# A change to a kernel

A Trainium2 kernel in raw Bass. Each change is traced through the code before it is run; then its result is given, and at the end why.

## The inputs

From the reference program:

~~~python
D_MODEL = 1024
BATCH = 1
SEQ = 256
DEPTH = 1
CHUNK = 64
ATT_HEADS = 8
HEAD_DIM = 64
ATT_WIDTH = ATT_HEADS * HEAD_DIM
LRU_WIDTH = D_MODEL - ATT_WIDTH
LRU_BLOCKS = 8
LRU_BLOCK_DIM = LRU_WIDTH // LRU_BLOCKS
CONV_WIDTH = 4
LRU_C = 8.0
Q_BLOCK = 128
N_GROUPS = 4
EXPERTS_PER_GROUP = 8
TOP_K_INNER = 2
D_EXPERT = 256
RMS_EPS = 1e-6
IN_SIZES = (ATT_WIDTH, ATT_WIDTH, ATT_WIDTH, ATT_HEADS, LRU_WIDTH, LRU_WIDTH)
IN_COLS = sum(IN_SIZES)
DEPTH_2 = 4
N_MIXERS = 3
D_FF = 2816
NORM_EPS = 1e-6
HALF_STEP = 0.5
ML_HEADS = 4
ML_DQK = D_MODEL // 8
ML_DV = D_MODEL // 4
ML_CHUNK = 64
ML_CONV = 4
ML_GATE_CAP = 15.0
ML_IN = 2 * ML_HEADS * ML_DQK + 2 * ML_HEADS * ML_DV + 2 * ML_HEADS
RW_HEAD = 64
RW_HEADS = D_MODEL // RW_HEAD
RW_LORA_W = 64
RW_LORA_A = 64
RW_LORA_G = 128
RW_LN_EPS = 64e-5
RT_HEADS = 4
RT_DK = D_MODEL // RT_HEADS
RT_DV = 2 * RT_DK
RT_CHUNK = 128
RT_ROPE_BASE = 10000.0
RT_IN = 2 * RT_HEADS * RT_DK + 2 * RT_HEADS * RT_DV
F32 = jnp.float32
def setup_inputs(seed=0):
    out = dict(first_inputs(seed))
    for name, value in second_inputs(seed + 1).items():
        if name != "x":
            out[name + "_2"] = value
    return out
def setup_inputs(seed=0):
    import zlib
    import numpy as np
    out = dict(_drawn_inputs(seed))
    spreads = {}
    factors = {'b_a': 8.0, 'b_x': 4.278, 'b_group': 2.821}
    for name, (base, spread) in spreads.items():
        noise = np.random.default_rng([zlib.crc32(name.encode()), seed]).standard_normal(out[name].shape)
        drawn = base * np.exp(spread * noise) if base else spread * noise
        out[name] = jnp.asarray(drawn.astype(out[name].dtype))
    for name, factor in factors.items():
        out[name] = (out[name] * factor).astype(out[name].dtype)
    return out
~~~

## The kernel

This version passes the check below. Parts that the changes do not touch are left out, as marked.

~~~python
from contextlib import ExitStack
import concourse.bass as bass
import numpy as np
from concourse import mybir
F32, F32R, I32 = mybir.dt.float32, mybir.dt.float32r, mybir.dt.int32
ACT, ALU = mybir.ActivationFunctionType, mybir.AluOpType
AX = mybir.AxisListType.X
P, T, D = 128, 256, 1024
KT, TT = D // P, T // P
RING, BANKS = 3, 4
PW = 256
EPS = 1e-6
# ... lines 13 to 16 left out
GROUPS, PER_GROUP = 4, 8
# ... lines 18 to 22 left out
RW_HEADS, RW_N, RW_CHUNK = 16, 64, 64
VEC = {}
# ... lines 25 to 28 left out
    VEC[_name] = (_at, _rows)
    _at += _rows
VEC_ROWS = _at
VEC_TILES = -(-VEC_ROWS // P)
# ... lines 33 to 40 left out
CON_COLS = _at
# ... lines 42 to 74 left out
class Counts:
# ... lines 76 to 81 left out
        self.lows = 0
# ... lines 83 to 90 left out
        self.end = "load"
        self.times = 1.0
        self.late = []
        self.home = 0
    @property
    def quarter(self):
        return 4 * self.x if self.end in ("plain", "norm") else 4 * (self.x - 1)
    def crossed(self):
        if self.end in ("plain", "norm"):
            self.x += 1
            self.sums += 1
        if self.end == "norm":
            self.adds += 1
            self.gain += 1
        self.x_stats += 1
        self.end = "ready"
    def norm(self, low=True):
        self.norms += 1
        self.lows += low
    def ends(self, kind, times=1.0, home=0):
        self.end, self.times, self.late, self.home = kind, times, [self.p - 2, self.p - 1], home
# ... lines 112 to 119 left out
def block_kernel(nc, d, out, consts, decays):
    ctx = ExitStack()
    with ctx:
        def sem(name):
            return ctx.enter_context(nc.semaphore(name))
# ... lines 125 to 131 left out
        X = sb("X", [P, TT, D])
        act_at = top[0]
        act_both = sb("act_both", [P, KT, 2 * T], F32R)
        act_hi, act_lo = act_both[:, :, 0:T], act_both[:, :, T:2 * T]
# ... lines 136 to 138 left out
        w_hi = sb("w_hi", [P, RING, KT * PW], F32R)
        w_lo = sb("w_lo", [P, RING, KT * PW], F32R)
        gain_offset = [top[0]]
        gain = sb("gain", [P, D])
        vecs = sb("vecs", [P, VEC_TILES * P])
        con = sb("con", [P, CON_COLS])
# ... lines 145 to 148 left out
        ssq = sb("ssq", [P, 8])
        msq = sb("msq", [P, 4])
        rstd = sb("rstd", [P, 4])
# ... lines 152 to 154 left out
        scratch = sb("scratch", [P, TT, D])
        silu_out = sb("silu_out", [P, 2, 2 * T])
        gated = sb("gated", [P, 2, 2 * T])
        diag = gated[:, 0, 0:TT * P].rearrange("p (t c) -> p t c", t=TT)
        work0 = top[0]
        assert work0 < nc.sbuf_usable_end
        def layout(prefix, *specs, at=None):
            a = work0 if at is None else at
            made = []
            for name, shape, *dt in specs:
                made.append(nc.alloc_sbuf_tensor_at(f"{prefix}_{name}", shape, dt[0] if dt else F32, offset=a))
# ... lines 166 to 169 left out
        def home_of(at):
            if at not in homes:
                homes[at] = [nc.alloc_sbuf_tensor_at(f"home_{part}{at}", [P, KT * PW], F32R, offset=work0 + at + j * KT * PW * 4)
                             for j, part in enumerate(("hi", "lo"))]
            return homes[at]
        bank = [ctx.enter_context(nc.psum_tensor(f"bank{i}", [P, 512], F32)) for i in range(BANKS)]
        acc = [ctx.enter_context(nc.psum_tensor(f"acc{i}", [P, 512], F32)) for i in range(BANKS)]
        raw_loaded = [sem(f"raw_loaded{i}") for i in range(RING)]
        hi_made = sem("hi_made")
        lo_made = sem("lo_made")
        tensor_done = sem("tensor_done")
        evacuated = [sem(f"evacuated{i}") for i in range(BANKS)]
        acc_done = sem("acc_done")
# ... lines 183 to 189 stand in the diff
        diag_ready = sem("diag_ready")
        turned = sem("turned")
        norm_hi = sem("norm_hi")
        normed = sem("normed")
        first_turned = sem("first_turned")
# ... lines 195 to 202 left out
        ident_loaded, consts_loaded = sem("ident_loaded"), sem("consts_loaded")
        cleared = sem("cleared")
        mix_loaded, mix_turned, mix_ready = sem("mix_loaded"), sem("mix_turned"), sem("mix_ready")
# ... lines 206 to 211 left out
        class Order:
            def __init__(self, eng, name):
                self.eng, self.sem, self.n = eng, order[name], 0
            def __call__(self, ins):
                self.n += 1
                ins.then_inc(self.sem, 1)
                self.eng.wait_ge(self.sem, self.n)
# ... lines 219 to 224 left out
        ident = C("ident")
        def sp_panel(sp, p, slot, views):
            if not isinstance(p, int) or p >= RING:
                sp.wait_ge(lo_made, p - (RING - 1))
# ... lines 229 to 236 left out
        def act_split(act, slot, loads, used, size=KT * PW, rows=P):
            act.wait_ge(raw_loaded[slot], 16 * loads)
            if used is not None:
                act.wait_ge(tensor_done, used)
            act.activation(w_hi[0:rows, slot, 0:size], raw[0:rows, slot, 0:size], ACT.Copy).then_inc(hi_made, 1)
        def dve_split(dve, p, slot, size=KT * PW, rows=P):
            dve.wait_ge(hi_made, p + 1)
            dve.tensor_tensor(w_lo[0:rows, slot, 0:size], raw[0:rows, slot, 0:size],
                              w_hi[0:rows, slot, 0:size].bitcast(F32), ALU.subtract).then_inc(lo_made, 1)
# ... lines 246 to 259 left out
        def wait_evacuated(eng, n):
            eng.wait_ge(evacuated[n % BANKS], n // BANKS + 1)
# ... lines 262 to 265 left out
        def pe_columns_T(pe, b, slot, hi=act_hi, lo=act_lo, wait=None):
# ... lines 267 to 285 left out
        def pe_columns_tok(pe, b, slot, hi=act_hi, lo=act_lo):
            for t in range(TT):
                for k in range(KT):
                    w, tok = slice(k * PW, k * PW + PW), slice(t * P, t * P + P)
# ... lines 290 to 292 left out
        def pe_narrow_half(pe, n, t, a, cols, wait=None):
            for k in range(KT):
                if wait:
                    wait(k)
                tok = slice(t * P, t * P + P)
# ... lines 298 to 306 left out
        def pe_rows(pe, slot, k0, start, hi=mix_hi, lo=mix_lo):
            for k in range(2):
                for t in range(TT):
                    for half in range(2):
                        w, tok = slice(k * D + half * 512, k * D + half * 512 + 512), slice(t * P, t * P + P)
# ... lines 312 to 314 left out
        def pe_last_rows(pe, panels, ready):
            for t in range(TT):
                tok = slice(t * P, t * P + P)
# ... lines 318 to 320 left out
                for k in range(2):
                    for half in range(2):
                        w = slice(k * D + half * 512, k * D + half * 512 + 512)
                        last = split_product(pe, acc[2 * t + half][:, :], hi[:, k0 + k, tok], lo[:, k0 + k, tok],
                                             w_hi[:, slot, w], w_lo[:, slot, w], False, False)
# ... lines 326 to 330 left out
                for half in range(2):
                    for k in range(2):
                        w = slice(k * D + half * 512, k * D + half * 512 + 512)
                        last = split_product(pe, acc[2 * t + half][:, :], hi[:, k0 + k, tok], lo[:, k0 + k, tok],
                                             w_hi[:, slot, w], w_lo[:, slot, w], False, k == 1)
                    last.then_inc(tensor_done if t == half == 1 else acc_done, 1)
        def pe_project(pe, c, panels, columns, first=0, **more):
            for j in range(first, panels):
                p, n = c.p + j, c.n + j
                pe.wait_ge(lo_made, p + 1)
# ... lines 341 to 351 stand in the diff
            def acc_sum(q):
                if q < 3:
                    act.wait_ge(acc_done, 3 * c.sums + q + 1)
                else:
                    act.wait_ge(tensor_done, c.e)
                if q >= 2:
                    act.wait_ge(acc_summed, 4 * c.adds + q - 1)
                act.activation(silu_out[:, q % 2, :], acc[q][:, :], ACT.Square,
                               scale=1.0 / (32.0 * c.times), accum_out=ssq[:, q:q + 1]).then_inc(acc_summed, 1)
            def x_sum(t):
                wait_x(act, c, t, 0)
                act.activation(scratch[:, t, 0:512], X[:, t, 0:512], ACT.Square, scale=1.0 / 32.0,
                               accum_out=ssq[:, 4 + 2 * t:5 + 2 * t]).then_inc(x_summed_act, 1)
            def spread(t):
                act.wait_ge(x_rstd, 2 * c.x_stats + t + 1)
                act.activation(diag[:, t, :], ident, ACT.Copy, scale=rstd[:, 2 + t:3 + t]).then_inc(diag_ready, 1)
            def high(t):
                for j in range(KT // 2):
                    act.wait_ge(turned, 8 * c.norms + 4 * t + j + 1)
                    for m in range(2):
                        k = 2 * j + m
                        last = act.activation(dst[:, k, t * P:t * P + P], turn_place(c, t, k), ACT.Copy,
                                              scale=vecs[:, g + k:g + k + 1])
                    last.then_inc(norm_hi, 1)
            def next_panel(i):
                for p in c.late[i:i + 1] if late else []:
                    if p + RING < TOTAL_PANELS:
                        act_split(act, (p + RING) % RING, loads(p + RING), c.e, *ODD.get(p + RING, ()))
            if norm:
                acc_sum(0)
                acc_sum(1)
            if home is not None:
                q = c.late[0] + RING
                act.wait_ge(raw_loaded[q % RING], 16 * loads(q))
# ... lines 386 to 394 stand in the diff
                spread(0)
            if norm:
                acc_sum(3)
            if c.end == "summed":
# ... lines 399 to 407 stand in the diff
                    next_panel(0)
# ... lines 409 to 424 stand in the diff
                    q, cols = 2 * t + half, slice(half * 512, half * 512 + 512)
                    dve.wait_ge(acc_summed, 4 * c.adds + q + 1)
                    dve.tensor_tensor(scratch[:, t, cols], acc[q][:, :], gain[:, cols], ALU.mult).then_inc(acc_scaled, 1)
            def add(t):
                if c.end == "norm":
                    dve.wait_ge(acc_rstd, 2 * c.adds + t + 1)
                    for half in range(2):
                        x, cols = X[:, t, half * 512:half * 512 + 512], slice(half * 512, half * 512 + 512)
                        dve.wait_ge(acc_scaled, 4 * c.adds + 2 * t + half + 1)
                        dve.scalar_tensor_tensor(x, scratch[:, t, cols], rstd[:, t:t + 1], x, ALU.mult,
                                                 ALU.add).then_inc(x_quarter, 1)
                elif c.end == "plain":
# ... lines 437 to 440 left out
                    for half in range(2):
                        x = X[:, t, half * 512:half * 512 + 512]
                        dve.tensor_tensor(x, x, acc[2 * t + half][:, :], ALU.add).then_inc(x_quarter, 1)
            def x_sum(t):
                if c.end != "summed":
                    wait_x(dve, c, t, 1)
                    dve_x_sum(dve, t)
            def lower(t):
                for j in range(KT // 2):
                    dve.wait_ge(norm_hi, 8 * c.norms + 4 * t + j + 1)
                    for m in range(2):
                        k, tok = 2 * j + m, slice(t * P, t * P + P)
                        last = dve.scalar_tensor_tensor(act_lo[:, k, tok], turn_place(c, t, k), vecs[:, g + k:g + k + 1],
                                                        act_hi[:, k, tok].bitcast(F32), ALU.mult, ALU.subtract)
                    last.then_inc(normed, 1)
            def next_panel(i):
                for p in c.late[i:i + 1] if late else []:
                    dve_ahead(dve, p)
            norm = c.end == "norm"
# ... lines 460 to 463 left out
            if norm and g is None:
                gained(1)
                add(1)
                c.crossed()
                return
            x_sum(0)
            if norm:
                gained(1)
                if g is not None and low:
                    lower(0)
# ... lines 474 to 481 stand in the diff
                    next_panel(0)
                else:
                    q = c.late[0] + RING
                    dve.wait_ge(hi_made, q + 1)
# ... lines 486 to 502 stand in the diff
                pool.tensor_tensor(rstd[:, out:out + 1], msq[:, out:out + 1], exponent[:, 0:1], ALU.pow).then_inc(ready, 1)
            for t in range(TT):
                if c.end == "norm":
                    pool.wait_ge(acc_summed, 4 * c.adds + 2 * t + 2)
                    rstd_of(2 * t, t, EPS / c.times ** 2, acc_rstd)
                    if not norm:
                        continue
                pool.wait_ge(x_summed_act, 2 * c.x_stats + t + 1)
                pool.wait_ge(x_summed_dve, 2 * c.x_stats + t + 1)
                rstd_of(4 + 2 * t, 2 + t, EPS, x_rstd)
            c.crossed()
# ... lines 514 to 519 stand in the diff
            pe.wait_ge(diag_ready, 2 * c.norms + t + 1)
            for k in range(KT):
                if k in (4, 6):
                    if t == 0:
                        pe_result_free(pe, c.n + k // 2)
                    elif low:
                        pe.wait_ge(normed, 8 * c.lows + k // 2 + 1)
                    else:
                        pe.wait_ge(norm_hi, 8 * c.norms + k // 2 + 1)
                last = pe.matmul(turn_place(c, t, k), X[:, t, k * P:k * P + P], diag[:, t, :], start=True, stop=True)
                if k % 2:
                    last.then_inc(turned, 1)
        def pe_cross(pe, c, low=True):
            for t in range(TT):
                pe_turn(pe, c, t, low)
            c.crossed()
            c.norm(low)
        def after_norm(pe, c, t):
            def wait(k):
                if k % 2 == 0:
                    pe.wait_ge(normed, 8 * (c.lows - 1) + 4 * t + k // 2 + 1)
            return wait
        def pe_half(pe, b, weights, t, wait=None):
            for k in range(KT):
                if wait:
                    wait(k)
                w, tok = slice(k * PW, k * PW + PW), slice(t * P, t * P + P)
                last = split_product(pe, bank[b][:, t * PW:t * PW + PW], act_hi[:, k, tok], act_lo[:, k, tok],
                                     weights[0][:, w], weights[1][:, w], k == 0, k == KT - 1)
            return last
        def pe_half_part(pe, b, weights, t, low):
            for k in range(KT):
                dst, w, tok = bank[b][:, t * PW:t * PW + PW], slice(k * PW, k * PW + PW), slice(t * P, t * P + P)
                if low:
                    pe.matmul(dst, act_hi[:, k, tok], weights[1][:, w], start=False, stop=k == KT - 1)
# ... lines 555 to 560 stand in the diff
            home = home if c.end == "norm" else None
            if home is not None:
                second = home_of(home)
            pe_turn(pe, c, 0)
            c.lows += 1
            pe_result_free(pe, n)
            pe.wait_ge(lo_made, p + 1)
            pe_half(pe, n % BANKS, first, 0, after_norm(pe, c, 0))
            if home is None:
                c.lows -= 1
                pe_turn(pe, c, 1)
                c.lows += 1
            pe_result_free(pe, n + 1)
            if home is None:
                pe.wait_ge(lo_made, p + 2)
                pe_half(pe, (n + 1) % BANKS, second, 0)
            else:
                pe.wait_ge(hi_made, p + 2)
                pe_half_part(pe, (n + 1) % BANKS, second, 0, False)
                c.lows -= 1
                pe_turn(pe, c, 1)
                c.lows += 1
                pe.wait_ge(lo_made, p + 2)
                pe_half_part(pe, (n + 1) % BANKS, second, 0, True)
            pe_half(pe, n % BANKS, first, 1, after_norm(pe, c, 1)).then_inc(tensor_done, 1)
            pe_half(pe, (n + 1) % BANKS, second, 1).then_inc(tensor_done, 1)
            c.lows -= 1
            c.crossed()
            c.norm()
        def pool_load_gain(pool, c, src):
            if c.gain:
                pool.wait_ge(x_quarter, 4 * c.x)
# ... lines 593 to 612 left out
        def pe_units(pe, c, units):
            p0, r0 = c.p, c.n
            def pair(p, off, u0, i, between=None):
                for j in range(2):
                    pe.wait_ge(lo_made, p + (j + 1))
# ... lines 618 to 630 left out
            def down(p, off, i2, u_mod, start):
                pe.wait_ge(lo_made, p + 1)
# ... lines 633 to 649 left out
            def ready(i):
                pe.wait_ge(lo_made, p0 + tail + i)
                pe.wait_ge(hidden_ready, c.hidden + units - 1 + i)
            pe_last_rows(pe, [((p0 + tail - 1 + i) % RING, mix_hi, mix_lo, 2 * ((units + i) % 2)) for i in range(2)], ready)
        def act_units(act, c, units):
            p0, r0, e0 = c.p, c.n, c.e
            def cross(u, h, j, i):
                for m in range(2):
                    r = r0 + 2 + 4 * (u - 1) + 2 * j + m
                    act.wait_ge(tensor_done, 10 * i + (e0 + 2 + 5 * (u - 1) + 2 * j + m + 1))
                    act.activation(scratch[:, h, (2 * j + m) * T:(2 * j + m + 1) * T], bank[r % BANKS][:, T:2 * T],
                                   ACT.Copy).then_inc(cross_copied, 1)
            def silu(u, h, i):
                act.wait_ge(gate_summed, 4 * i + (2 * c.silus + 2 * u))
                act.activation(silu_out[:, h, :], gated[:, h, :], ACT.Silu).then_inc(silu_ready, 1)
            def cast(u, h, i):
                act.wait_ge(product_made, 4 * i + (2 * c.silus + 2 * u))
                act.activation(mix_hi[:, 2 * h:2 * h + 2, :].rearrange("p a b -> p (a b)"), gated[:, h, :],
                               ACT.Copy).then_inc(hi_done, 1)
# ... lines 669 to 673 left out
            act.activation(silu_out[:, 0, :], bank[r0 % BANKS][:, :], ACT.Silu).then_inc(evacuated[r0 % BANKS], 1)
# ... lines 675 to 677 left out
            act.activation(mix_hi[:, 0:2, :].rearrange("p a b -> p (a b)"), acc[0][:, :], ACT.Copy).then_inc(hi_done, 1)
# ... lines 679 to 698 left out
        def dve_units(dve, c, units):
# ... lines 700 to 719 left out
            def low(h, u):
                dve.wait_ge(hi_done, u + (hi0 + 1))
                dve.tensor_tensor(mix_lo[:, 2 * h:2 * h + 2, :].rearrange("p a b -> p (a b)"), gated[:, h, :],
                                  mix_hi[:, 2 * h:2 * h + 2, :].rearrange("p a b -> p (a b)").bitcast(F32),
                                  ALU.subtract).then_inc(hidden_ready, 1)
# ... lines 725 to 731 left out
            dve.tensor_tensor(mix_lo[:, 0:2, :].rearrange("p a b -> p (a b)"), acc[0][:, :],
                              mix_hi[:, 0:2, :].rearrange("p a b -> p (a b)").bitcast(F32),
                              ALU.subtract).then_inc(hidden_ready, 1)
# ... lines 735 to 766 left out
        for name, (first, rows) in VEC.items():
# ... lines 768 to 788 left out
        (f_w,) = layout("setup_f", ("w", [P, KT, F_ROWS]), at=work0 + 8192)
        f_hi, f_lo = layout("setup_f2", ("hi", [P, KT, F_ROWS], F32R), ("lo", [P, KT, F_ROWS], F32R), at=work0 + 12288)
        f_loads = [(f_w[:, :, at:at + ATT_HEADS], d["w_in"][0].rearrange("(k p) c -> p k c", p=P)[:, :, 3 * ATT_W:3 * ATT_W + 8])
                   for at in (0, 64)]
        MIX_ROWS = VEC["mix_norm"][1]
# ... lines 794 to 813 stand in the diff
            def done(self, ins, key, rep=0):
                assert self.count == rep * self.size + self.at[key], (key, self.count)
                self.count += 1
                ins.then_inc(self.sem, 1)
            def wait(self, eng, key, rep=0):
                eng.wait_ge(self.sem, rep * self.size + self.at[key] + 1)
# ... lines 820 to 840 left out
        att_act = Steps("att_act", ["f_exp", "lam_exp", "f_ln", "lam_ln"] + [("gates", j) for j in range(4)]
                        + [("powers", j) for j in range(4)] + [("exp", h) for h in range(4)] + ["sqrt"]
                        + [("exp", 4), ("exp", 5), ("lru_high", 0), ("lru_high", 1), ("high", 0), ("high", 1), ("exp", 6),
                           ("exp", 7), ("high", 2), ("high", 3)])
# ... lines 845 to 852 left out
        def att_moved(c):
            c.p += 14; c.n += len(A_RES); c.e += len(A_EV) + 2
            c.ends("plain")
            c.late = []
        def sp_att(sp, c):
            w = d["w_in"][0].rearrange("(k p) c -> p k c", p=P)
# ... lines 859 to 865 stand in the diff
                    for dst, src in f_loads:
                        sp.dma_start(dst, src).then_inc(f_loaded, 16)
                sp_panel(sp, p, p % RING, [(col_view(p % RING), w[:, :, at:at + PW])])
            w = d["w_out"][0].rearrange("(j k p) c -> j p k c", p=P, k=2)
            for j, rows in enumerate(A_OUT):
                p = c.p + len(A_PANELS) + j
                sp_panel(sp, p, p % RING, [(row_view(p % RING), w[rows])])
        def pool_att(pool, c):
# ... lines 874 to 878 left out
            for first in (0, 64):
                pool.dma_start(b_rows[first:first + ATT_HEADS, :],
                               d["b_forget"][0].rearrange("(h a) -> h a", a=1)).then_inc(b_loaded, 16)
            pool.wait_ge(consts_loaded, 16)
            pool.wait_ge(x_rstd, 2)
            for odd, key in enumerate(("even", "odd")):
                rows = slice(0, ATT_HEADS) if odd else slice(64, 64 + ATT_HEADS)
                pick = ident[rows, (0 if odd else 64) + odd:(0 if odd else 64) + ATT_HEADS:2]
# ... lines 887 to 895 left out
            for odd, key in enumerate(("c_even", "c_odd")):
                rows = slice(0, ATT_HEADS) if odd else slice(64, 64 + ATT_HEADS)
                att_pool.done(pool.tensor_copy(kz[rows, odd::2, :], f_c[rows, :].unsqueeze(1).to_broadcast([ATT_HEADS, 4, T])),
                              key)
# ... lines 900 to 906 stand in the diff
                last = pe.transpose(acc[0][:, j * P:j * P + P], rows_in[:, j, :], ident)
            last.then_inc(vec_turned, 1)
            def result(*key):
                pe_result_free(pe, N[key])
                return bank[N[key] % BANKS]
            def done(last):
                last.then_inc(tensor_done, 1)
            def project(x, j):
                p = c.p + A_PAN[x, j]
                pe.wait_ge(lo_made, p + 1)
# ... lines 917 to 946 left out
            def out_rows(j):
                p = c.p + len(A_PANELS) + j
                pe.wait_ge(lo_made, p + 1)
# ... lines 950 to 992 left out
            def ready(i):
                pe.wait_ge(lo_made, c.p + 13 + i)
                for pair in (2 * i, 2 * i + 1):
                    wait_evacuated(pe, N["values", pair])
# ... lines 997 to 1008 stand in the diff
                return bank[N[key] % BANKS]
            def read(last, *key):
                last.then_inc(evacuated[N[key] % BANKS], 1)
            def copy(dst, src, **more):
                return act.activation(dst, src, ACT.Copy, **more)
            def projected(x, j):
                pair = got(x, j)[:, :].rearrange("p (m t) -> p m t", m=2)
                if x in "qk":
                    for h in range(2):
                        rows, heads = slice(64 * h, 64 * h + 64), slice(4 * j + h, 4 * j + 4, 2)
                        last = copy((qz if x == "q" else kz)[rows, heads, :], pair[rows], scale=0.125 if x == "q" else 1.0)
                elif x == "v":
                    last = copy(v_tok[:, :, j * PW:j * PW + PW], pair)
                elif x == "gate":
# ... lines 1023 to 1051 left out
            def high(pair):
                att_act.done(copy(mix_hi[:, pair, :], got("values", pair)[:, 0:T]), ("high", pair))
# ... lines 1054 to 1057 left out
            act.activation(f_hi[:, :, :], f_w[:, :, :], ACT.Copy).then_inc(f_high, 1)
# ... lines 1059 to 1066 left out
            act.wait_ge(consts_loaded, 16)
# ... lines 1068 to 1081 left out
            act.activation(narrow_hi[:, :, :], narrow[:, :, :], ACT.Copy).then_inc(narrow_high, 1)
# ... lines 1083 to 1105 left out
            high(0)
            high(1)
# ... lines 1108 to 1112 left out
            high(2)
            act_split(act, (c.p + 13) % RING, loads(c.p + 13), E["out", 0])
            turned_copy(6)
            turned_copy(7)
            high(3)
# ... lines 1118 to 1130 stand in the diff
            def ahead(x, j):
                q = c.p + A_PAN[x, j] + RING
                dve_split(dve, q, q % RING)
            def conv(pair):
                wait_evacuated(dve, N["rec", pair])
# ... lines 1136 to 1165 left out
            def low(pair):
                att_act.wait(dve, ("high", pair))
# ... lines 1168 to 1171 left out
            dve.tensor_tensor(f_lo[:, :, :], f_w[:, :, :], f_hi[:, :, :].bitcast(F32), ALU.subtract).then_inc(f_low, 1)
            dve.wait_ge(vec_turned, 1)
            dve.tensor_copy(vecs[:, MIX_ROWS:], acc[0][:, MIX_ROWS:VEC_TILES * P]).then_inc(vec_ready, 1)
# ... lines 1175 to 1199 left out
            dve.tensor_tensor(narrow_lo[:, :, :], narrow[:, :, :], narrow_hi[:, :, :].bitcast(F32),
                              ALU.subtract).then_inc(narrow_low, 1)
# ... lines 1202 to 1307 left out
        def sp_moe(sp, c):
# ... lines 1309 to 1311 left out
            sp.wait_ge(lo_made, MOE_PANEL)
            sp.wait_ge(order_known, 1)
            first = [sp.value_load(g_id[0:1, r:r + 1], min_val=0, max_val=GROUPS - 1) * PER_GROUP for r in range(GROUPS)]
            for (kind, u), p in MOE_PAN.items():
                at = (p - MOE_PANEL) % RAW_RING
                if p >= MOE_PANEL + RAW_RING:
                    sp.wait_ge(lo_made, p - (RAW_RING - 1))
# ... lines 1319 to 1321 left out
        def pe_moe(pe, c):
# ... lines 1323 to 1365 left out
            for j in range(4):
                b = result("share", j)
                for h in range(2):
                    e = 2 * j + h
                    for t in range(TT):
                        last = pe.matmul(b[:, h * T + t * P:h * T + t * P + P], combine[:, t, e:e + 1].to_broadcast([P, P]),
                                         ident, start=True, stop=True)
# ... lines 1373 to 1379 left out
            def columns(kind, u):
                p = MOE_PAN[kind, u]
                slot = p % RING
                pe.wait_ge(lo_made, p + 1)
# ... lines 1384 to 1397 left out
            def half_rows(u, half):
                p, e, r = MOE_PAN["D", u], u % PER_GROUP, u // PER_GROUP
                slot = p % RING
                if half == 0:
                    pe.wait_ge(lo_made, p + 1)
# ... lines 1403 to 1410 left out
            def rows(u):
                p = MOE_PAN["D", u]
                pe.wait_ge(lo_made, p + 1)
# ... lines 1414 to 1456 left out
        def act_moe(act, c):
# ... lines 1458 to 1464 left out
            def split(p, used):
# ... lines 1466 to 1471 left out
                act.activation(w_hi[:, p % RING, :], moe_slab(p), ACT.Copy).then_inc(hi_made, 1)
            def ahead(kind, u):
                split(MOE_PAN[kind, u] + RING, E[kind, u])
            def gather(r, half):
                b = got("gather", r, half)
                for j in range(4):
                    k = 4 * half + j
                    last = act.activation(moe_xhi[:, r - 1, k * P:k * P + P], b[:, j * P:j * P + P], ACT.Copy,
                                          scale=vecs[:, g + k:g + k + 1])
# ... lines 1481 to 1486 left out
            for i, ranks in enumerate(((0, 2), (2, 3))):
                b = got("back", i)
                act.activation(moe_back[:, ranks[0]:ranks[1], :].rearrange("p a t -> p (a t)"),
                               b[:, 0:(ranks[1] - ranks[0]) * T], ACT.Copy).then_inc(evacuated[N["back", i] % BANKS], 1)
            split(MOE_PANEL, c.e)
            for j in range(4):
                b = got("share", j)
                act.activation(share[:, 2 * j:2 * j + 2, :].rearrange("p a t -> p (a t)"), b[:, :],
                               ACT.Copy).then_inc(evacuated[N["share", j] % BANKS], 1)
            split(MOE_PANEL + 1, c.e)
            split(MOE_PANEL + 2, c.e)
            def hidden_hi(u):
                h = u % 2
                if u < DENSE:
                    wait_evacuated(act, N["U", u])
                    act.activation(mix_hi[:, 2 * h:2 * h + 2, :].rearrange("p a b -> p (a b)"), gated[:, h, :],
                                   ACT.Copy).then_inc(hi_done, 1)
                else:
                    got("T", u)
                    act.activation(mix_hi[:, 2 * h:2 * h + 2, 0:P], part[h][:, 0:2 * P].rearrange("p (a b) -> p a b", a=2),
                                   ACT.Copy).then_inc(hi_done, 1)
            def outputs(u):
                r = u // PER_GROUP - 1
                for half, kind in enumerate(("D0", "D")):
                    got(kind, u)
                    act.activation(moe_xhi[:, r, half * 512:half * 512 + 512], outs[half][:, :],
                                   ACT.Copy).then_inc(out_hi, 1)
# ... lines 1514 to 1523 left out
            for u in range(DENSE, EXPERTS):
# ... lines 1525 to 1528 left out
                act.activation(silu_out[:, u % 2, 0:PW], part[u % 2][:, 0:PW], ACT.Silu).then_inc(silu_made, 1)
# ... lines 1530 to 1539 left out
        def dve_moe(dve, c):
# ... lines 1541 to 1560 left out
            def split(p):
# ... lines 1562 to 1564 left out
                dve.wait_ge(hi_made, p + 1)
                dve.tensor_tensor(w_lo[:, p % RING, :], moe_slab(p), w_hi[:, p % RING, :].bitcast(F32),
                                  ALU.subtract).then_inc(lo_made, 1)
# ... lines 1568 to 1596 left out
            dve.tensor_tensor(e_all[:, :, :], inner[:, :, :], over(small[:, 2, :], TT, 8),
                              ALU.subtract).then_inc(router, 1)
# ... lines 1599 to 1655 left out
            def product(u):
# ... lines 1657 to 1665 left out
                else:
                    r, e = u // PER_GROUP - 1, u % PER_GROUP
                    dve.wait_ge(silu_made, u - DENSE + 1)
                    dve.scalar_tensor_tensor(gated[:, h, 0:PW], silu_out[:, h, 0:PW], weight[:, r, e:e + 1],
                                             part[h][:, PW:2 * PW], ALU.mult, ALU.mult).then_inc(product_ready, 1)
            def hidden_lo(u):
                h = u % 2
                dve.wait_ge(hi_done, hi0 + u + 1)
                if u < DENSE:
                    dve.tensor_tensor(mix_lo[:, 2 * h:2 * h + 2, :].rearrange("p a b -> p (a b)"), gated[:, h, :],
                                      mix_hi[:, 2 * h:2 * h + 2, :].rearrange("p a b -> p (a b)").bitcast(F32),
                                      ALU.subtract).then_inc(hidden_ready, 1)
                else:
                    dve.tensor_tensor(mix_lo[:, 2 * h:2 * h + 2, 0:P], part[h][:, 0:2 * P].rearrange("p (a b) -> p a b", a=2),
                                      mix_hi[:, 2 * h:2 * h + 2, 0:P].bitcast(F32), ALU.subtract).then_inc(hidden_ready, 1)
            def outputs(u):
                r = u // PER_GROUP - 1
                for half in range(2):
                    cols = slice(half * 512, half * 512 + 512)
                    dve.wait_ge(out_hi, 2 * r + half + 1)
                    dve.tensor_tensor(moe_xlo[:, r, cols], outs[half][:, :], moe_xhi[:, r, cols].bitcast(F32),
                                      ALU.subtract).then_inc(out_lo, 1)
# ... lines 1688 to 1731 left out
        def dve_final(dve, c):
            dve_cross(dve, c)
            dve.wait_ge(gain_loaded, 16 * (c.gain + 1))
            for t in range(TT):
                dve.wait_ge(x_rstd, 2 * (c.x_stats - 1) + t + 1)
                for half in range(2):
                    cols = slice(half * 512, half * 512 + 512)
                    dve.scalar_tensor_tensor(X[:, t, cols], X[:, t, cols], rstd[:, 2 + t:3 + t], gain[:, cols],
                                             ALU.mult, ALU.mult).then_inc(x_quarter, 1)
                dve.wait_ge(x_quarter, 4 * c.x + 2 * t + 2)
# ... lines 1742 to 1773 left out
        def pe_out_panels(pe, c, panels, ready, src):
            for j in range(panels - 2):
                pe.wait_ge(lo_made, c.p + j + 1)
# ... lines 1777 to 1903 left out
        def act_ml(act, c, r):
# ... lines 1905 to 1961 left out
            for h in range(4):
                b = got("num", h)
                for t in range(TT):
                    last = act.activation(ml_qk[:, 2 * h + t, :], b[:, t * T:t * T + T], ACT.Square,
                                          scale=ml_rd[:, t, h:h + 1], accum_out=ml_ss[:, t, h:h + 1])
                ml_act.done(last, f"squares{h}", r)
            ml_pool.wait(act, "rs", r)
            for h in range(2):
                for t in range(TT):
                    last = act.activation(scratch[:, t, h * ML_DV:(h + 1) * ML_DV], acc[h][:, t * T:t * T + T], ACT.Copy,
                                          scale=ml_rs[:, t, h:h + 1])
                ml_act.done(last, f"scaled{h}", r)
            projected("o", 2)
            def high(j):
                ml_dve.wait(act, f"out{j}", r)
                ml_act.done(act.activation(mix_hi[:, 2 * j:2 * j + 2, :], ml_o[:, 2 * j:2 * j + 2, :], ACT.Copy), f"high{j}", r)
# ... lines 1978 to 2217 left out
        def act_rt(act, c):
# ... lines 2219 to 2233 left out
            def squares(h):
                for t in range(TT):
                    act.wait_ge(tensor_done, E["y", h, t])
                    last = act.activation(silu_out[:, 0, :], rt_y(h, t)[:, :], ACT.Square,
                                          accum_out=rt_ss[:, 2 * h + t:2 * h + t + 1])
# ... lines 2239 to 2242 left out
            def high(h):
                rt_dve.wait(act, f"mixed{h}")
                for i in range(2):
                    hi, lo, k = rt_out(4 * h + 2 * i)
                    act.activation(hi[:, k:k + 2, :], rt_g[:, 4 * h + 2 * i:4 * h + 2 * i + 2, :],
                                   ACT.Copy).then_inc(hi_done, 1)
# ... lines 2249 to 2323 left out
                dve.wait_ge(tensor_done, E["S", h])
# ... lines 2325 to 2403 left out
        L, CHUNKS = RW_CHUNK, T // RW_CHUNK
# ... lines 2405 to 2422 left out
        RW_PAN = {"k": 0, "l1": 4, "l2": 5, "r": 6, "v": 10, "out": 14}
# ... lines 2424 to 2495 left out
        def pe_rw(pe, c):
# ... lines 2497 to 2503 left out
            def mix_ready(x):
# ... lines 2505 to 2572 left out
            for ch in range(CHUNKS):
                tok = slice(ch * L, ch * L + L)
# ... lines 2575 to 2660 left out
            def out_rows(j, t, halves=(0, 1)):
                p, tok = c.p + RW_PAN["out"] + j, slice(t * P, t * P + P)
# ... lines 2663 to 2688 left out
        def act_rw(act, c):
            late, p0 = c.late, c.p
# ... lines 2691 to 2698 left out
            def high(x, quarters=range(4)):
                i = RW_MIXES.index(x)
                if i >= 2 and 0 in quarters:
                    act.wait_ge(tensor_done, E[{"a": ("k", 3), "g": ("l1", "w"), "r": ("l1", "a"), "v": ("l1", "g")}[x]])
                for q in quarters:
                    act.wait_ge(rw_mixed, 4 * i + q + 1)
                    act.activation(rw_set(x)[0][:, 2 * q:2 * q + 2, :], rw_mix(x)[:, 2 * q:2 * q + 2, :],
                                   ACT.Copy).then_inc(rw_mhi, 1)
# ... lines 2707 to 2727 left out
            def second(x, dst, v):
# ... lines 2729 to 2851 left out
        def dve_rw(dve, c):
# ... lines 2853 to 2984 left out
            for ch in range(CHUNKS):
# ... lines 2986 to 2994 left out
                tok = slice(ch * L, ch * L + L)
# ... lines 2996 to 3014 left out
                    read(dve.tensor_tensor(yt, yt, x[:, :], ALU.add), "X", ch, l)
                    rw_dve.done(dve.tensor_tensor(eight(z), eight(acc[ch][:, :]), mask(f"level{l + 1}"), ALU.mult),
                                ("link", ch, l + 1))
            def spread(a, n):
                return a.unsqueeze(2).to_broadcast([P, n, RW_N])
# ... lines 3020 to 3035 left out
            def scale(*part):
# ... lines 3037 to 3039 left out
                rw_dve.done(dve.tensor_tensor(y, y, spread(rw_var[:, part[0], k0:k1], k1 - k0), ALU.mult), ("scale", *part))
            def out(*part):
                k0, k1 = rw_cols(part)
                ch = part[0]
                tok = slice(ch * L, ch * L + L)
# ... lines 3045 to 3055 left out
            def state(ch, half):
                cols = slice(256 * half, 256 * half + 256)
                new, old = rw_S[:, (ch + 1) % 2, cols], rw_S[:, ch % 2, cols]
                end = rw_end[:, 4 * half:4 * half + 4, ch:ch + 1].to_broadcast([P, 4, RW_N])
                dve.wait_ge(tensor_done, E["S", ch, half])
# ... lines 3061 to 3110 left out
            rw_pool.done(pool.tensor_tensor(norm, norm, exponent[:, 0:32], ALU.pow), "norm")
# ... lines 3112 to 3128 left out
                    rw_pool.done(pool.tensor_tensor(v, v, exponent[:, 0:k1 - k0], ALU.pow), ("rstd", *part))
# ... lines 3130 to 3140 left out
        at = 0
# ... lines 3142 to 3148 left out
        def _(sp):
# ... lines 3150 to 3160 left out
        def _(pool):
# ... lines 3162 to 3171 left out
        def _(act):
# ... lines 3173 to 3182 left out
        def _(dve):
# ... lines 3184 to 3193 left out
        def _(pe):
# ... lines 3195 to 3222 left out
~~~

## The check

Each version is built for the chip and then run in the instruction-level simulator with its race detector on. The run must end, and the outputs must be finite and agree with the reference within bounds. A version can fail by a data race, a semaphore race, a deadlock, NaN or inf, wrong values, a read of memory that it has not written, or a refusal by the build. The simulator fills memory that was never written with NaN and refuses most reads of bytes that still belong to an earlier tile. The race detector takes semaphore waits and drains, with what follows from them, as order. Queue order serves between TensorE's matmuls and transposes, except in the row-tile case below; on another engine it does not order a compute instruction's write after an earlier compute instruction's read, whatever the distance. It also counts as data races, when nothing orders them, two engines on one PSUM bank and 32-partition quadrant, reads included; two matmuls from different row tiles of one tiling mode into one bank and quadrant; and two Pool instructions in which different Q7 cores both read or both write the same 16 partitions, the cores being counted from each operand's start partition. A wait on an engine's compute instruction covers its earlier compute instructions. Most reads of SBUF or PSUM bytes last written under another tensor's name are refused, padding included.

## Change 1, to the kernel above

~~~diff
--- before.py
+++ after.py
@@ -183,7 +183,8 @@
         acc_scaled = sem("acc_scaled")
         acc_summed = sem("acc_summed")
         acc_rstd = sem("acc_rstd")
-        x_loaded = sem("x_loaded")
+        x_loaded = [sem(f"x_loaded{t}") for t in range(TT)]
+        warmer_ready = sem("warmer_ready")
         x_quarter = sem("x_quarter")
         x_summed_act, x_summed_dve = sem("x_summed_act"), sem("x_summed_dve")
         x_rstd = sem("x_rstd")
@@ -341,11 +342,8 @@
                 pe_result_free(pe, n)
                 columns(pe, n % BANKS, p % RING, **(more if j == 0 else {})).then_inc(tensor_done, 1)
         def wait_x(eng, c, t, half):
-            if c.end == "load":
-                eng.wait_ge(x_loaded, 16)
-            else:
-                eng.wait_ge(x_quarter, c.quarter + 2 * t + half + 1)
-        def act_cross(act, c, g=None, dst=act_hi, low=True, late=True, between=None, home=None):
+            eng.wait_ge(x_quarter, c.quarter + 2 * t + half + 1)
+        def act_cross(act, c, g=None, dst=act_hi, low=True, late=True, home=None):
             norm = c.end == "norm"
             home = home if norm else None
             last = norm and g is None
@@ -386,9 +384,6 @@
                 act.activation(home_of(home)[0][:, :], raw[:, q % RING, :], ACT.Copy).then_inc(hi_made, 1)
             if not last:
                 x_sum(0)
-            if between:
-                x_sum(1)
-                between(0)
             if norm:
                 acc_sum(2)
             if g is not None:
@@ -399,9 +394,7 @@
                 x_sum(1)
             if g is not None:
                 high(0)
-            if between:
-                between(1)
-            elif not last and c.end != "summed":
+            if not last and c.end != "summed":
                 x_sum(1)
             if g is not None:
                 if home is None:
@@ -409,16 +402,39 @@
                 spread(1)
                 high(1)
                 next_panel(1)
-                if between:
-                    between(2)
                 c.late = []
             c.crossed()
             if g is not None:
                 c.norm(low)
+        def act_load(act, c, g):
+            def spread(t):
+                act.wait_ge(x_rstd, t + 1)
+                act.activation(diag[:, t, :], ident, ACT.Copy, scale=rstd[:, 2 + t:3 + t]).then_inc(diag_ready, 1)
+            def high(t):
+                for j in range(KT // 2):
+                    act.wait_ge(turned, 4 * t + max(j + 1, 4 * t * (j // 2)))
+                    for k in (2 * j, 2 * j + 1):
+                        last = act.activation(act_hi[:, k, t * P:t * P + P], turn_place(c, t, k), ACT.Copy,
+                                              scale=vecs[:, g + k:g + k + 1])
+                    last.then_inc(norm_hi, 1)
+            act.wait_ge(x_loaded[0], 16)
+            act.activation(scratch[:, 0, 0:512], X[:, 0, 0:512], ACT.Square, scale=1.0 / 32.0,
+                           accum_out=ssq[:, 4:5]).then_inc(x_summed_act, 1)
+            act.wait_ge(ident_loaded, 16)
+            act.wait_ge(mix_ready, 1)
+            spread(0)
+            act_split(act, 0, 1, None)
+            spread(1)
+            high(0)
+            act_split(act, 1, 1, None)
+            high(1)
+            act_split(act, 2, 1, None)
+            c.crossed()
+            c.norm()
         def dve_x_sum(dve, t):
             dve.scalar_tensor_tensor(scratch[:, t, 512:D], X[:, t, 512:D], 1.0 / D, X[:, t, 512:D], ALU.mult, ALU.mult,
                                      accum_out=ssq[:, 5 + 2 * t:6 + 2 * t]).then_inc(x_summed_dve, 1)
-        def dve_cross(dve, c, g=None, low=True, late=True, between=None, home=None):
+        def dve_cross(dve, c, g=None, low=True, late=True, home=None):
             home = home if c.end == "norm" else None
             def gained(t):
                 for half in range(2):
@@ -474,8 +490,6 @@
             add(1)
             x_sum(1)
             if g is not None:
-                if between:
-                    between(0)
                 if low and not norm:
                     lower(0)
                 if home is None:
@@ -486,17 +500,39 @@
                     dve.wait_ge(x_rstd, 2 * c.x_stats + 2)
                     dve.tensor_tensor(home_of(home)[1][:, :], raw[:, q % RING, :], home_of(home)[0][:, :].bitcast(F32),
                                       ALU.subtract).then_inc(lo_made, 1)
-                if between:
-                    between(1)
                 if low:
                     lower(1)
                 next_panel(1)
-                if between:
-                    between(2)
                 c.late = []
             c.crossed()
             if g is not None:
                 c.norm(low)
+        def dve_load(dve, c, g):
+            def lower(t):
+                for j in range(KT // 2):
+                    dve.wait_ge(norm_hi, 4 * t + max(j + 1, 4 * t * (j // 2)))
+                    for k in (2 * j, 2 * j + 1):
+                        tok = slice(t * P, t * P + P)
+                        last = dve.scalar_tensor_tensor(act_lo[:, k, tok], turn_place(c, t, k), vecs[:, g + k:g + k + 1],
+                                                        act_hi[:, k, tok].bitcast(F32), ALU.mult, ALU.subtract)
+                    last.then_inc(normed, 1)
+            dve.wait_ge(mix_turned, 1)
+            dve.tensor_copy(vecs[:, 0:MIX_ROWS], acc[3][:, 0:MIX_ROWS]).then_inc(mix_ready, 1)
+            dve.wait_ge(x_loaded[0], 16)
+            dve_x_sum(dve, 0)
+            dve.wait_ge(x_loaded[1], 16)
+            dve_x_sum(dve, 1)
+            dve.wait_ge(x_summed_act, 1)
+            dve.scalar_tensor_tensor(scratch[:, 1, 0:512], X[:, 1, 0:512], 1.0 / D, X[:, 1, 0:512], ALU.mult, ALU.mult,
+                                     accum_out=ssq[:, 6:7]).then_inc(x_summed_act, 1)
+            dve.wait_ge(mix_ready, 1)
+            dve_split(dve, 0, 0)
+            lower(0)
+            lower(1)
+            dve_split(dve, 1, 1)
+            dve_split(dve, 2, 2)
+            c.crossed()
+            c.norm()
         def pool_cross(pool, c, norm=True, low=True):
             def rstd_of(a, out, eps, ready):
                 own_pool(pool.tensor_scalar(msq[:, out:out + 1], ssq[:, a:a + 1], ssq[:, a + 1:a + 2], eps, ALU.add, ALU.add))
@@ -514,6 +550,10 @@
             if norm:
                 c.norm(low)
         def turn_place(c, t, k):
+            if c.end == "load":
+                b = acc[2 * t + k // 2] if k < 4 else bank[1 if t else k // 2]
+                at = k % (4 if t and k > 3 else 2)
+                return b[:, at * P:at * P + P]
             b = acc[2 * t + k // 2] if k < 4 else bank[(c.n + k // 2) % BANKS]
             return b[:, k % 2 * P:k % 2 * P + P]
         def pe_turn(pe, c, t, low=True):
@@ -555,6 +595,34 @@
                 else:
                     pe.matmul(dst, act_hi[:, k, tok], weights[0][:, w], start=k == 0, stop=False)
                     pe.matmul(dst, act_lo[:, k, tok], weights[0][:, w], start=False, stop=False)
+        def pe_load(pe, c):
+            p, n = c.p, c.n
+            first, second = ((w_hi[:, q % RING, :], w_lo[:, q % RING, :]) for q in (p, p + 1))
+            for t in range(TT):
+                pe.wait_ge(diag_ready, t + 1)
+                for k in range(KT):
+                    last = pe.matmul(turn_place(c, t, k), X[:, t, k * P:k * P + P], diag[:, t, :], start=True, stop=True)
+                    if k % 2:
+                        last.then_inc(turned, 1)
+            dst = bank[n % BANKS][:, 0:PW]
+            for k in range(KT):
+                pe.wait_ge(hi_made, p + 1)
+                pe.wait_ge(norm_hi, k // 2 + 1)
+                pe.matmul(dst, act_hi[:, k, 0:P], first[0][:, k * PW:k * PW + PW], start=k == 0, stop=False)
+            pe.wait_ge(lo_made, p + 1)
+            for k in range(KT):
+                pe.matmul(dst, act_hi[:, k, 0:P], first[1][:, k * PW:k * PW + PW], start=False, stop=False)
+            for k in range(KT):
+                pe.wait_ge(normed, k // 2 + 1)
+                pe.matmul(dst, act_lo[:, k, 0:P], first[0][:, k * PW:k * PW + PW], start=False, stop=k == KT - 1)
+            c.lows += 1
+            pe_half(pe, n % BANKS, first, 1, after_norm(pe, c, 1)).then_inc(tensor_done, 1)
+            pe.wait_ge(lo_made, p + 2)
+            pe_half(pe, (n + 1) % BANKS, second, 0)
+            pe_half(pe, (n + 1) % BANKS, second, 1).then_inc(tensor_done, 1)
+            c.lows -= 1
+            c.crossed()
+            c.norm()
         def pe_cross_halves(pe, c, home=None):
             p, n = c.p, c.n
             first, second = ((w_hi[:, q % RING, :], w_lo[:, q % RING, :]) for q in (p, p + 1))
@@ -794,20 +862,27 @@
         def act_setup(act):
             act.dma_start(con[:, 0:P], consts[:, 0:P]).then_inc(ident_loaded, 16)
             act.dma_start(*vec_loads[0]).then_inc(mix_loaded, 16)
-            act.dma_start(X[:, :, :], d["x"][0].rearrange("(t p) c -> p t c", p=P)).then_inc(x_loaded, 16)
-            act.dma_start(con[:, P:], consts[:, P:]).then_inc(consts_loaded, 16)
+            for t in range(TT):
+                act.dma_start(X[:, t, :], d["x"][0, t * P:t * P + P, :]).then_inc(x_loaded[t], 16)
             act.wait_ge(cleared, 1)
             act.activation(silu_out[:, 0, 0:32], exponent[:, :], ACT.Square)
         def dve_setup(dve):
             dve.memset(exponent[:, :], -0.5).then_inc(cleared, 1)
+            dve.memset(gated[:, 1, :], 0.0).then_inc(warmer_ready, 1)
             dve.memset(rows_in[:, VEC_TILES - 1, :], 0.0).then_inc(cleared, 1)
             dve.memset(f_w[:, :, :], 0.0).then_inc(cleared, 1)
         def pe_setup(pe):
+            def warmer(n):
+                for _ in range(n):
+                    pe.matmul(acc[2][:, :], gated[:, 1, 0:P], gated[:, 1, :], start=True, stop=True)
+            pe.wait_ge(warmer_ready, 1)
+            warmer(2)
             pe.wait_ge(ident_loaded, 16)
             pe.wait_ge(mix_loaded, 16)
             pe.matmul(acc[3][:, 0:MIX_ROWS], rows_in[0:MIX_ROWS, 0, :], ident[0:MIX_ROWS, 0:MIX_ROWS], start=True,
                       stop=True).then_inc(mix_turned, 1)
             pe.wait_ge(mix_ready, 1)
+            warmer(3)
         class Steps:
             def __init__(self, name, steps):
                 self.sem, self.at, self.size, self.count = sem(name), {k: i for i, k in enumerate(steps)}, len(steps), 0
@@ -859,7 +934,10 @@
             for j, (part, half) in enumerate(A_PANELS):
                 p = c.p + j
                 at = IN_A[part] + half * PW
+                if j == 1:
+                    sp.wait_ge(x_loaded[0], 16)
                 if j == RING:
+                    sp.dma_start(con[:, P:], consts[:, P:]).then_inc(consts_loaded, 16)
                     sp.wait_ge(cleared, 3)
                     for dst, src in vec_loads[1:]:
                         sp.dma_start(dst, src).then_inc(vec_loaded, 16)
@@ -900,7 +978,7 @@
                 att_pool.wait(pool, key)
             att_moved(c)
         def pe_att(pe, c):
-            pe_cross_halves(pe, c)
+            pe_load(pe, c)
             N, E = att_places(c)
             pe.wait_ge(vec_loaded, 16 * len(vec_loads[1:]))
             for j in range(VEC_TILES):
@@ -997,12 +1075,7 @@
             pe_last_rows(pe, [((c.p + 12 + i) % RING, mix_hi, mix_lo, 2 * i) for i in range(2)], ready)
             att_moved(c)
         def act_att(act, c):
-            def first_split(p):
-                act_split(act, p, 1, None)
-                if p == 0:
-                    act.wait_ge(ident_loaded, 16)
-                    act.wait_ge(mix_ready, 1)
-            act_cross(act, c, VEC["mix_norm"][0], between=first_split)
+            act_load(act, c, VEC["mix_norm"][0])
             N, E = att_places(c)
             def got(*key):
                 act.wait_ge(tensor_done, E[key])
@@ -1118,13 +1191,7 @@
             att_moved(c)
         def dve_att(dve, c):
             own = own_dve
-            def first_split(p):
-                if p == 0:
-                    dve.wait_ge(mix_turned, 1)
-                    dve.tensor_copy(vecs[:, 0:MIX_ROWS], acc[3][:, 0:MIX_ROWS]).then_inc(mix_ready, 1)
-                    dve.wait_ge(mix_ready, 1)
-                dve_split(dve, p, p)
-            dve_cross(dve, c, VEC["mix_norm"][0], between=first_split)
+            dve_load(dve, c, VEC["mix_norm"][0])
             N, E = att_places(c)
             def read(last, *key):
                 last.then_inc(evacuated[N[key] % BANKS], 1)
~~~

### Trace

1. Hunks in order.
 - Semaphores: `x_loaded` becomes a list of two; `warmer_ready` is new.
 - `wait_x` loses its "load" branch; `act_cross` and `dve_cross` lose `between`.
 - New `act_load`: scratch[:,0,0:512], ssq 4, diag, act_hi, w_hi slots 0 to 2; semaphores x_summed_act, diag_ready, norm_hi, hi_made.
 - New `dve_load`: vecs, scratch, ssq 5 to 7, act_lo, w_lo slots 0 to 2; semaphores mix_ready, x_summed_dve, x_summed_act, normed, lo_made.
 - `turn_place` gets a "load" layout: acc[0..3], bank[2], bank[3], bank[1].
 - New `pe_load`: those places, then bank[0] and bank[1].
 - Setup: X loaded in two DMAs; zeroed gated[:,1,:]; warm-up matmuls into acc[2].
 - SP: a wait on `x_loaded[0]` at j == 1; the constants DMA moves to j == RING.
 - The three `*_att` bodies call the new functions.

2. X loads. DMA t fills X[:,t,:], [128,1024], from a [128,1024] source and adds 16 to `x_loaded[t]`, so no two DMAs share a semaphore. ACT reads X[:,0,0:512] after `x_loaded[0]`; DVE reads half 0 after `x_loaded[0]` and half 1 after `x_loaded[1]`. PE reads X[:,1] after `diag_ready` 2. That comes from ACT's `spread(1)`, which follows `x_rstd` 2, then Pool's wait on `x_summed_dve` 2, then DVE's `x_loaded[1]` wait. Every reader is covered.

3. Is `x_summed_act`, now incremented by two engines, a semaphore race? ACT gives 1. DVE's increment sits behind `dve.wait_ge(x_summed_act, 1)`, so it can only be the second. Pool waits 1, then 2; only ACT can supply the first and only DVE the second. ACT's next increment, for value 3, comes after its `x_rstd` 2 wait, hence after DVE's. Ordered. The bytes are disjoint: ssq 4 from ACT, 5, 7 and 6 from DVE; scratch[:,1,0:512] is DVE's alone here. The scales agree: (1/32)² = 1/1024 = 1/D.

4. mix_norm vector. PE transposes rows_in into acc[3] and gives `mix_turned`; DVE waits, copies, gives `mix_ready`, and waits for it itself before `lower`. ACT and PE wait for it too. PE's setup waits on `mix_ready` while DVE needs only `mix_turned`, issued earlier on PE: no cycle. The t=1 turns into acc[3] follow that wait, so DVE's read of acc[3] is finished. `MIX_ROWS` is assigned before the engine bodies call `dve_load`.

5. Warm-up. DVE writes gated[:,1,:] under that name before `warmer_ready`; PE waits 1. Operands are fp32 in SBUF, 128 stationary columns and 512 moving, output one 2 KiB bank, within the Trainium skill's PSUM limit of 512 fp32 per matmul. acc[2] is also the t=1, k=0..1 turn place, written later by PE and read only after `turned` 5. TensorE queue order serves between those writes. diag is gated[:,0,0:256], disjoint from the zeros. No printed early access to acc[2] comes from another engine. The `cleared` count stays 1 exponent, 2 rows_in, 3 f_w.

6. Turn places. t=0: k 0,1 acc[0]; 2,3 acc[1]; 4,5 bank[2]; 6,7 bank[3]. t=1: k 0,1 acc[2]; 2,3 acc[3]; k 4..7 bank[1] at columns 0, 128, 256, 384. Nothing is reused within the turns, so the missing `pe_result_free` and `normed` waits leave no overwrite.
 Does ACT read bank[1] while PE still writes it? `high(1)` waits 4 + max(j+1, 4*(j//2)): 5, 6, 8, 8. At j=2 all eight `turned` increments are in. At t=0 the waits are 1, 2, 3, 4, each a whole bank.

7. DVE against ACT on those banks. `lower(0)` waits norm_hi 1, 2, 3, 4, separate banks per j. `lower(1)` waits 5, 6, 8, 8, so ACT has finished both pairs in bank[1] before DVE enters. The shared-bank question closes on `4 * t * (j // 2)`.

8. `pe_load` products, p=0 and n=0. bank[0] was no turn place. hi·hi at k waits `hi_made` 1 and `norm_hi` k//2+1, the increment that follows act_hi k. hi·lo waits `lo_made` 1. lo·hi waits `normed` 1, 1, 2, 2 up to 4. start is set only at the first matmul and stop at the last. The second half's start clears only bits, after the first half is complete, which the Trainium skill's PSUM page allows: data stays.
 `c.lows += 1` makes `after_norm` wait 0 + 4 + k//2 + 1 = 5 to 8, as `lower(1)` supplies. `normed` 8 also means DVE has left bank[1], and ACT before it. Then panel 1 overwrites bank[1] with no further hazard. tensor_done rises at bank[0] finished and again at bank[1] finished, two increments as `pe_cross_halves` gave.

9. Deadlock trial.
 ACT: x_sum(0), spread(0), split 0, spread(1), high(0), split 1, high(1), split 2.
 DVE: copy, three sums, split 0, lower(0), lower(1), split 1, split 2.
 PE turns need only diag_ready 1 and 2, and neither ACT spread needs PE turns. Split 0 needs raw slot 0, which SP loads with no wait. Split 1 needs SP's panel 1, behind `x_loaded[0]`, a DMA issued on ACT's queue in setup. DVE lower(1) needs high(1), which needs split 1 but not DVE's split 1. PE needs `lo_made` 2 only after `normed` 8. SP's panel 3 needs `lo_made` 1. No cycle.

10. Counters after the phase: turned 8, norm_hi 8, normed 8, diag_ready 2, x_summed_act 2, x_summed_dve 2, hi_made 3, lo_made 3. `crossed()` leaves x at 0 and sets x_stats 1, end "ready"; `norm()` sets norms and lows to 1. PE undoes its extra lows first. These fit the 8*norms and 2*x_stats formulas. `late` starts as [], so its missing reset changes nothing.

11. Constants moved to SP. con[:,P:] is still signalled by one DMA adding 16 to `consts_loaded`, issued before SP's `cleared` wait, with no dependence on Pool or ACT's later waits. Pool reads ident after `consts_loaded` and `x_rstd` 2; is ident itself covered? `x_rstd` 2 follows `x_summed_dve`, DVE's `mix_turned` wait, and PE's `ident_loaded` wait. Covered. Other users of the constants are left out; their semaphore keeps its meaning.

12. Later reuse. bank[2] and bank[3] go to the next projections: their DVE reads ended before `normed` 4, which PE has waited for. acc[0] takes the vector transposes after the same wait. A DVE rewrite of scratch[:,1,0:512] follows its own sum through `norm_hi` 5, diag_ready 2 and x_rstd 2. act_split of panel 3 relies on tensor_done as before.

13. Weighing: no fault found. The riskiest new access is bank[1], turned into by four matmuls, read by two engines, then reused for panel 1. The `max(j + 1, 4 * t * (j // 2))` waits and PE's `normed` 8 wait close it. Left-out lines, such as another user of `x_loaded`, are the remaining doubt. The forecast is a pass.

Verdict before the run: it passes the check (chance of passing: 87 in 100).

### Result

The version passed the check. It also gave the right result on a Trainium2 chip.

## Why change 1 passed

A near version failed with a data race:

~~~text
PsumBankConflict: PSUM bank conflict (core 0): Activation READ(acc0) and the earlier PE WRITE(acc0) both use PSUM bank 4, partitions 0-31, and nothing orders them: the earlier instruction is PE instruction #10 and engine Activation is only synchronized with PE instructions through #8.
Prior Instruction I-8776 :  PE Matmult out=[dt.float32@acc0_set+384:[[512, 128], [1, 128]]] in=[dt.float32@gated_68_set:[[1024, 128], [1, 128]], dt.float32@X_49_set+384:[[2048, 128], [1, 128]]] start_tensor_calc=True stop_tensor_calc=True tile_size=(128, 128) tile_position=(0, 0)  update:S[turned]++1
[cut]
~~~

From that version to this one:

~~~diff
--- before.py
+++ after.py
@@ -413,5 +413,5 @@
             def high(t):
                 for j in range(KT // 2):
-                    act.wait_ge(turned, 4 * t + j + 1)
+                    act.wait_ge(turned, 4 * t + max(j + 1, 4 * t * (j // 2)))
                     for k in (2 * j, 2 * j + 1):
                         last = act.activation(act_hi[:, k, t * P:t * P + P], turn_place(c, t, k), ACT.Copy,
@@ -511,5 +511,5 @@
             def lower(t):
                 for j in range(KT // 2):
-                    dve.wait_ge(norm_hi, 4 * t + j + 1)
+                    dve.wait_ge(norm_hi, 4 * t + max(j + 1, 4 * t * (j // 2)))
                     for k in (2 * j, 2 * j + 1):
                         tok = slice(t * P, t * P + P)
@@ -552,5 +552,7 @@
         def turn_place(c, t, k):
             if c.end == "load":
-                return acc[2 * t + k // 4][:, k % 4 * P:k % 4 * P + P]
+                b = acc[2 * t + k // 2] if k < 4 else bank[1 if t else k // 2]
+                at = k % (4 if t and k > 3 else 2)
+                return b[:, at * P:at * P + P]
             b = acc[2 * t + k // 2] if k < 4 else bank[(c.n + k // 2) % BANKS]
             return b[:, k % 2 * P:k % 2 * P + P]
~~~

The change could most easily have broken where ACT and DVE read turned blocks while PE is still writing others. `turn_place` now gives each pair of blocks its own bank: `acc[2 * t + k // 2]` for k below 4, and for t = 0 `bank[2]` and `bank[3]`. Only t = 1, k = 4 to 7 share a bank, `bank[1]`. At t = 1 `4 * t + max(j + 1, 4 * t * (j // 2))` gives 5, 6, 8, 8; the two 8s are the waits for `bank[1]`, so ACT enters it after all eight `turned` increments. The same form on `norm_hi` admits DVE after ACT's last read.

The near version used `acc[2 * t + k // 4]`, which puts t = 0, k = 0 to 3 in `acc[0]`, and waited 4t + j + 1. ACT's first read needed only `turned` 1. The message shows PE writing `acc0_set+384` (k = 3) from `X_49_set+384` while ACT reads acc0. For that pair the deciding line is the new `turn_place`: at t = 0 the new wait is still j + 1. The new waits are needed for t = 1.

The rule is one engine at a time per PSUM bank and 32-partition quadrant. It comes from the check's text, the message and the Trainium skill's page on PSUM.

The trace in hindsight. The forecast was right, by the right cause. Steps 6 and 7 decided it: whole banks for waits 1 to 4 at t = 0 and for 5 and 6 at t = 1, then 8 and 8 for `bank[1]`, on ACT and again on DVE.



Steps 10 and 12 rest partly on left-out lines: the starting counts, and "act_split of panel 3 relies on tensor_done as before". Step 11 leaves other users of the constants unseen. In the simulator the result settles these and the doubt about "another user of `x_loaded`"; the chip run showed right values.

To carry over. When a change packs several matmul outputs into one PSUM bank and 32-partition quadrant, check that each reading engine's wait covers the last write into that bank, and that the wait of the engine that reads later also covers the other engine's last read of it, not only the block it reads.
